# A change to a kernel

A Trainium2 kernel in raw Bass. Each change is traced through the code before it is run; then its result is given, and at the end why.

## The inputs

From the reference program:

~~~python
D_MODEL = 1024
BATCH = 1
SEQ = 1024
DEPTH = 1
CHUNK = 64
Q_BLOCK = 128
DIFF_HEADS = 4
DIFF_DH = 64
DIFF_QK_W = DIFF_HEADS * 2 * DIFF_DH
DIFF_V_W = DIFF_HEADS * 2 * DIFF_DH
GLA_HEADS = 4
GLA_DK = 64
GLA_DV = 128
GLA_QK_W = GLA_HEADS * GLA_DK
GLA_V_W = GLA_HEADS * GLA_DV
GLA_RANK = 16
GLA_GATE_NORM = 16.0
IN_WIDTHS = (DIFF_QK_W, DIFF_QK_W, DIFF_V_W,
             GLA_QK_W, GLA_QK_W, GLA_V_W, GLA_V_W, GLA_RANK,
             D_MODEL, D_MODEL)
IN_WIDTH = sum(IN_WIDTHS)
N_EXPERTS = 32
TOP_K = 4
D_FF = D_MODEL
SWIGLU_LIMIT = 7.0
SWIGLU_ALPHA = 1.702
MOE_BLOCK = 128
N_MOD = 6
EPS = 1e-6
kernel_name = 'hybrid_diffattn_gla_moe_block'
_drawn_inputs = setup_inputs
def setup_inputs(seed: int = 0) -> dict:
    key = jax.random.key(seed)
    ks = jax.random.split(key, 26)
    f32 = jnp.float32
    L, D, E, F = DEPTH, D_MODEL, N_EXPERTS, D_FF
    def nrm(k, shape, scale):
        return jax.random.normal(k, shape, f32) * scale
    return {
        'x': nrm(ks[0], (BATCH, SEQ, D), 1.0),
        'c': nrm(ks[1], (BATCH, D), 1.0),
        'w_ada': nrm(ks[2], (L, D, N_MOD * D), D ** -0.5),
        'b_ada': nrm(ks[3], (L, N_MOD * D), 0.02),
        'norm1_g': 1.0 + nrm(ks[4], (L, D), 0.1),
        'w_in': nrm(ks[5], (L, D, IN_WIDTH), D ** -0.5),
        'lambda_q1': nrm(ks[6], (L, DIFF_DH), 0.1),
        'lambda_k1': nrm(ks[7], (L, DIFF_DH), 0.1),
        'lambda_q2': nrm(ks[8], (L, DIFF_DH), 0.1),
        'lambda_k2': nrm(ks[9], (L, DIFF_DH), 0.1),
        'diff_norm_g': 1.0 + nrm(ks[10], (L, 2 * DIFF_DH), 0.1),
        'w_alpha_up': nrm(ks[11], (L, GLA_RANK, GLA_QK_W), GLA_RANK ** -0.5),
        'b_alpha': nrm(ks[12], (L, GLA_QK_W), 0.1),
        'gla_norm_g': 1.0 + nrm(ks[13], (L, GLA_DV), 0.1),
        'w_branch_diff': nrm(ks[14], (L, DIFF_V_W, D), DIFF_V_W ** -0.5),
        'w_branch_gla': nrm(ks[15], (L, GLA_V_W, D), GLA_V_W ** -0.5),
        'w_out': nrm(ks[16], (L, D, D), D ** -0.5),
        'norm2_g': 1.0 + nrm(ks[17], (L, D), 0.1),
        'w_router': nrm(ks[18], (L, D, E), D ** -0.5),
        'b_router': nrm(ks[19], (L, E), 0.01),
        'w_gate_up': nrm(ks[20], (L, E, D, 2 * F), D ** -0.5),
        'b_gate_up': nrm(ks[21], (L, E, 2 * F), 0.01),
        'w_down': nrm(ks[22], (L, E, F, D), F ** -0.5),
        'b_down': nrm(ks[23], (L, E, D), 0.01),
        'final_norm_g': 1.0 + nrm(ks[24], (D,), 0.1),
    }
def setup_inputs(seed=0):
    import zlib
    import numpy as np
    out = dict(_drawn_inputs(seed))
    spreads = {}
    factors = {'lambda_q1': 125.968,
     'lambda_k2': 142.472,
     'b_gate_up': 8.0,
     'b_down': 8.0,
     'lambda_k1': 5.047}
    for name, (base, spread) in spreads.items():
        noise = np.random.default_rng([zlib.crc32(name.encode()), seed]).standard_normal(out[name].shape)
        drawn = base * np.exp(spread * noise) if base else spread * noise
        out[name] = jnp.asarray(drawn.astype(out[name].dtype))
    for name, factor in factors.items():
        out[name] = (out[name] * factor).astype(out[name].dtype)
    return out
~~~

## The kernel

This version passes the check below. Parts that the changes do not touch are left out, as marked.

~~~python
import math
from contextlib import ExitStack
import concourse.bass as bass
from concourse import mybir
F32 = mybir.dt.float32
F32R = mybir.dt.float32r
I32 = mybir.dt.int32
U32 = mybir.dt.uint32
ALU = mybir.AluOpType
ACT = mybir.ActivationFunctionType
AX = mybir.AxisListType.X
P = 128
D = 1024
SEQ = 1024
KT = D // P
NT = SEQ // P
CHUNK = 64
HEADS = 4
DH = 64
DV = 128
RANK = 16
# ... lines 22 to 29 left out
N = 512
# ... lines 31 to 34 left out
LIST = SEQ
# ... lines 36 to 47 left out
    def __init__(self, eng, sem, base=0):
        self.eng, self.sem, self.base, self.n = eng, sem, base, 0
# ... lines 50 to 59 left out
def next_offset(nc):
    return -(-nc.sbuf_base // 32) * 32
# ... lines 62 to 65 left out
def phase_modulate(nc, m):
    sem, sb = m.sem, m.scoped
# ... lines 68 to 73 left out
    with ExitStack() as ctx:
# ... lines 75 to 78 left out
        part = sb(ctx, "part0", [P, 2, 2, N], F32)
# ... lines 80 to 141 left out
        def _(act):
# ... lines 143 to 159 left out
            for k in range(KT):
                act.wait_ge(turned, k + 1)
                act.activation(vt[:, k], pt[:, k % TURNED], ACT.Copy).then_inc(kept, 1)
            def high(k):
# ... lines 164 to 167 left out
                act.activation(m.hTH[:, k], vt[:, k], ACT.Copy).then_inc(hi_done, 1)
# ... lines 169 to 179 left out
        def _(pool):
# ... lines 181 to 188 left out
            pool.dma_start(m.lrT[RANK:RANK + 1, :], ones_row[:]).then_inc(ones_out, 16)
            pool.wait_ge(ones_out, 16)
        @block.vector
        def _(dve):
# ... lines 193 to 229 left out
            def low(k):
                dve.wait_ge(hi_done, k + 1)
                dve.tensor_tensor(m.hTL[:, k], vt[:, k], m.hTH[:, k].bitcast(F32), ALU.subtract).then_inc(lo_done, 1)
# ... lines 233 to 250 left out
        def _(pe):
# ... lines 252 to 259 left out
            def add_sums(h):
                pe.wait_ge(part_done, counts((h + 1) * KT)[1])
                for v in range(2):
                    for j in range(HALF):
                        ins = pe.matmul(pv[:, h, v * HALF + j:v * HALF + j + 1], part[:, h, v, j * P:(j + 1) * P], one[:], start=False, stop=(h == 1),
# ... lines 265 to 289 left out
def load_w_in(m, eng, q, done):
    w = m.w_in[0].rearrange("(k p) n -> p k n", p=P)
    eng.dma_start(m.win_raw[:, q % 2], w[:, :, W_IN_COLUMNS[q]:W_IN_COLUMNS[q] + N]).then_inc(done, 16)
UNITS = 8
CHUNKS = 6
SWISH = 3
def phase_project(nc, m):
    sem, sb = m.sem, m.scoped
    with ExitStack() as ctx:
        raw = m.win_raw
        wH = sb(ctx, "win_hi", [P, 2, KT, N], F32R)
        wL = sb(ctx, "win_lo", [P, 2, KT, N], F32R)
        outb = sb(ctx, "out_stage", [P, 4, N], F32)
        wada = sb(ctx, "wada_later", [P, 2, D], F32)
        part = sb(ctx, "part", [P, 2, D], F32)
        ones = sb(ctx, "ones_mod", [P, P], F32)
# ... lines 306 to 311 stand in the diff
        unit = sem("p_unit")
        evac = sem("p_evac")
# ... lines 314 to 328 left out
        def by_token(q):
            return q < 4
        @block.gpsimd
        def _(pool):
            for q in range(1, CHUNKS):
# ... lines 334 to 339 stand in the diff
                j, k = i // KT, i % KT
                sp.dma_start(wada[:, i % 2], m.w_ada[0, k * P:(k + 1) * P, (2 + j) * D:(3 + j) * D]).then_inc(wada_in[i % 2], 16)
# ... lines 342 to 345 left out
            for q in range(CHUNKS):
                for x in range(UNITS):
                    u = q * UNITS + x
# ... lines 349 to 355 left out
                    if by_token(q):
                        to = m.by_token[q, x * P:(x + 1) * P, :]
# ... lines 358 to 360 left out
            for i in range(4):
                sp.wait_ge(stored[i], 16 * 2 * CHUNKS)
        @block.scalar
        def _(act):
            def piece(q, k):
                if k == 0 and q:
                    act.wait_ge(raw_in[q % 2], 16 * ((q + 1) // 2))
                act.activation(wH[:, q % 2, k], raw[:, q % 2, k], ACT.Copy).then_inc(hi, 1)
            for k in range(KT):
                piece(0, k)
            for q in range(CHUNKS):
                for x in range(UNITS):
                    if q + 1 < CHUNKS:
                        if x == 0 and q:
                            act.wait_ge(unit, q * UNITS)
                        piece(q + 1, x)
                    act.wait_ge(unit, q * UNITS + x + 1)
# ... lines 378 to 380 left out
                        act.activation(outb[:, x % 4], ps[:, x % 4], ACT.Sigmoid).then_inc(sigm, 1)
                    else:
# ... lines 383 to 388 stand in the diff
                dve.wait_ge(hi, q * KT + k + 1)
                dve.tensor_tensor(wL[:, q % 2, k], raw[:, q % 2, k], wH[:, q % 2, k].bitcast(F32), ALU.subtract).then_inc(lo, 1)
            def vector_part(i):
                j, k = i // KT, i % KT
                dve.wait_ge(wada_in[i % 2], 16 * (i // 2 + 1))
                if k == 0:
                    ins = dve.tensor_scalar(part[:, j % 2], wada[:, i % 2], m.csil[:, k:k + 1], None, ALU.mult)
                else:
                    dve.wait_ge(part_done, i)
                    ins = dve.scalar_tensor_tensor(out=part[:, j % 2], in0=wada[:, i % 2], scalar=m.csil[:, k:k + 1], in1=part[:, j % 2], op0=ALU.mult, op1=ALU.add)
# ... lines 399 to 405 left out
            for q in range(CHUNKS):
                for x in range(UNITS):
                    u = q * UNITS + x
                    if q + 1 < CHUNKS:
# ... lines 410 to 414 left out
                            dve.wait_ge(bada_in, 32)
                        add_bias(u // KT - 1)
# ... lines 417 to 422 stand in the diff
        @block.tensor
        def _(pe):
            def broadcast(j):
# ... lines 426 to 428 left out
                for half in range(2):
                    ins = pe.matmul(pm[:, half], ones[:], part[:, j % 2, half * N:(half + 1) * N], start=True, stop=True)
                ins.then_inc(bcast_done, 1)
            pe.wait_ge(ones_set, 1)
            for q in range(CHUNKS):
                b = q % 2
                for x in range(UNITS):
                    u = q * UNITS + x
# ... lines 437 to 440 left out
                    for k in range(KT):
                        if x == 0:
                            pe.wait_ge(lo, q * KT + k + 1)
                        if by_token(q):
                            a = (m.hTH[:, k, x * P:(x + 1) * P], m.hTL[:, k, x * P:(x + 1) * P])
                            w = (wH[:, b, k], wL[:, b, k])
                        else:
                            mt, half = x // 2, x % 2
                            a = (wH[:, b, k, mt * P:(mt + 1) * P], wL[:, b, k, mt * P:(mt + 1) * P])
                            w = (m.hTH[:, k, half * N:(half + 1) * N], m.hTL[:, k, half * N:(half + 1) * N])
                        ins = three(pe, ps[:, x % 4], a, w, k == 0, k == KT - 1)
                    ins.then_inc(unit, 1)
def phase_attention(nc, m):
# ... lines 454 to 462 stand in the diff
        bias = sb(ctx, "a_bias", [P, 2, SEQ], F32)
        lam = sb(ctx, "a_lam", [P, 8], F32)
# ... lines 465 to 469 left out
        at = sb(ctx, "a_at", [P, SEQ], F32)
# ... lines 471 to 474 left out
        rank_raw = sb(ctx, "wr_raw", [P, KT, RANK], F32)
        rank_hi = sb(ctx, "wr_hi", [P, KT, RANK], F32R)
        rank_lo = sb(ctx, "wr_lo", [P, KT, RANK], F32R)
# ... lines 478 to 483 left out
        on = at[:].rearrange("p (b j n) -> p b j n", b=2, j=G)
# ... lines 485 to 489 left out
        head_in = [sem(f"a_head_in{i}") for i in range(2)]
# ... lines 491 to 507 left out
        rstd = sem("a_rstd")
        normed = sem("a_normed")
# ... lines 510 to 515 stand in the diff
        gate_lo = sem("a_gate_lo")
        rank_hi_done = sem("a_rank_hi")
        rank_lo_done = sem("a_rank_lo")
        gate_done = sem("a_gate_done")
        gate_out = sem("a_gate_out")
        gate_stored = sem("a_gate_stored")
        block = ctx.enter_context(nc.Block())
        U = 2 * NT
        PAIRS = HEADS // 2
        GROUPS = 4 * N // P
# ... lines 526 to 540 stand in the diff
        @block.sync
        def _(sp):
# ... lines 543 to 550 stand in the diff
                    sp.wait_ge(pv, U * i + (b + 1) * NT)
# ... lines 552 to 560 stand in the diff
            w = m.w_in[0].rearrange("(k p) n -> p k n", p=P)
            def load(g):
# ... lines 563 to 585 stand in the diff
                        pool.dma_start(m.lrT[0:RANK, i0 * N:(i0 + 1) * N], outb[0:RANK]).then_inc(gate_stored, 16)
            pool.wait_ge(gate_stored, 16 * PAIRS * PAIR_TILES)
        def of(b, i):
            return b * NT + i
        @block.tensor
        def _(pe):
            def score_of(i0, b, i):
# ... lines 593 to 599 stand in the diff
                    for c in range(0, L, N):
                        w = min(N, L - c)
                        ins = pe.matmul(pS[:, p, c:c + w], qT[r, b, i * P:(i + 1) * P], kT[r, b, c:c + w], start=True, stop=True)
                    ins.then_inc(score, 1)
            def turn_of(i0, b, i):
# ... lines 605 to 607 left out
                for c in range(i + 1):
                    ins = pe.transpose(pT[:, c * P:(c + 1) * P], at[:, c * P:(c + 1) * P], m.ident[:])
                ins.then_inc(turned, 1)
            def value_of(i0, b, i):
                u = of(b, i) + U * i0
                pe.wait_ge(aT_done, u + 2)
# ... lines 614 to 619 stand in the diff
            def gate_part(i0, k_, part):
                x = tile_at(i0, k_)
                u = gate_of(i0, k_)
                g, half = u // 2, u % 2
                if part == 0:
                    pe.wait_ge(gate_lo, g + 1)
                    pe.wait_ge(gate_out, x)
                for k in range(part * KT // 2, (part + 1) * KT // 2):
                    cols = slice(half * N, (half + 1) * N)
                    ins = three(pe, pG[:], (wH[:, g % 2, k], wL[:, g % 2, k]), (m.hTH[:, k, cols], m.hTL[:, k, cols]), k == 0, k == KT - 1)
                if part:
# ... lines 631 to 637 stand in the diff
                ins.then_inc(gate_done, 1)
            def turn_out(i0, g):
                pe.wait_ge(normed, U // G * i0 + g + 1)
                pe.wait_ge(lo, U // G * i0 + g + 1)
# ... lines 642 to 644 left out
            pe.sem_inc(biased, 2)
            pe.sem_inc(kept_done, 1)
# ... lines 647 to 674 stand in the diff
        def _(dve):
            v = Count(dve, vec)
# ... lines 677 to 688 left out
            def lambda_ready():
                v = Count(dve, lam_ready)
                dve.wait_ge(lame_done, 1)
# ... lines 692 to 697 stand in the diff
                                  wH[:, g % 2].bitcast(F32).rearrange("p k n -> p (k n)"), ALU.subtract).then_inc(gate_lo, 1)
            def rank_low():
                dve.wait_ge(rank_hi_done, 1)
                dve.tensor_tensor(rank_lo[:], rank_raw[:], rank_hi[:].bitcast(F32), ALU.subtract).then_inc(rank_lo_done, 1)
            start = v.n
            def body(i0):
# ... lines 704 to 715 left out
                def mix_of(b, i):
# ... lines 717 to 723 left out
                    v.step(dve.tensor_scalar(at[:, 0:L], pr[:, s, 0, 0:L], ri[:, s, 0:1], None, ALU.mult))
                    dve.scalar_tensor_tensor(out=at[:, 0:L], in0=pr[:, s, 1, 0:L], scalar=ri[:, s, 1:2], in1=at[:, 0:L],
# ... lines 726 to 730 left out
                def norm_of(g):
                    dve.wait_ge(rstd, i0 + 1)
                    dve.wait_ge(turned_o, U // G * i0 + g + 1)
                    units = slice(g * G, (g + 1) * G)
                    dve.tensor_tensor(on[:, g % 2], kept[:, units], nrm[:, 2, units].unsqueeze(2).to_broadcast([P, G, DV]), ALU.mult).then_inc(normed, 1)
                def low_of(g):
                    dve.wait_ge(hi, U // G * i0 + g + 1)
                    per = NT // G
                    at_ = (slice(None), 2 * i0 + g // per, slice(g % per * G * P, (g % per + 1) * G * P))
                    dve.scalar_tensor_tensor(out=m.aTL[at_], in0=pQ[:].rearrange("p j n -> p (j n)"), scalar=m.cols[:, 0:1],
                                             in1=m.aTH[at_].bitcast(F32), op0=ALU.mult, op1=ALU.subtract).then_inc(lo, 1)
                seq = [(b, i) for b in range(2) for i in range(NT)]
                def low_behind(k):
                    u = gate_of(i0, k)
                    if u % 2 and u // 2 + 1 < GROUPS:
                        gate_low(u // 2 + 1)
                for n in range(U + 1):
# ... lines 748 to 751 left out
                    if n >= 2:
                        keep(*seq[n - 2])
# ... lines 754 to 773 stand in the diff
            head_pairs(dve, body)
# ... lines 775 to 795 stand in the diff
            def body(i0):
                def exp_of(b, i):
# ... lines 798 to 804 left out
                def copy_of(b, i):
# ... lines 806 to 808 left out
                    act.activation(aT[:, 0:(i + 1) * P], pT[:, 0:(i + 1) * P], ACT.Copy).then_inc(aT_done, 1)
# ... lines 810 to 814 left out
                def high_of(g):
                    act.wait_ge(turned_o, U // G * i0 + g + 3)
                    per = NT // G
# ... lines 818 to 823 stand in the diff
                    if n < U:
                        exp_of(*seq[n])
                    if i0 == 0 and n == 0:
                        act.wait_ge(lam_done, 4)
# ... lines 828 to 837 stand in the diff
                square_of(*seq[U - 1])
                act.wait_ge(sumsq, U * i0 + U + 1)
# ... lines 840 to 851 stand in the diff
def phase_gla(nc, m):
    sem, sb = m.sem, m.scoped
    HALF = NT // 2
    with ExitStack() as ctx:
# ... lines 856 to 858 left out
        lr = sb(ctx, "g_lr", [RANK + 1, SEQ], F32)
        wup = sb(ctx, "g_wup", [RANK + 1, 256], F32)
# ... lines 861 to 894 left out
        v_in = [sem(f"g_v_in{i}") for i in range(2)]
# ... lines 896 to 920 left out
        lo = sem("g_lo")
# ... lines 922 to 934 left out
        def _(sp):
            sp.dma_start(lr[:], m.lrT[:, :]).then_inc(once_in, 16)
            sp.dma_start(bd[:], m.b_down[0]).then_inc(bd_in, 16)
            def load(t, b):
                sp.dma_start(qk[:, b].rearrange("p a n -> p (a n)"), m.by_token[1, t * P:(t + 1) * P, :]).then_inc(tile_in[b], 16)
            def load_v(t, b):
                rows = slice(t * P, (t + 1) * P)
                sp.dma_start(gv[:, b].rearrange("p h n -> p (h n)"), m.by_token[2, rows, :]).then_inc(v_in[b], 16)
                sp.dma_start(gr[:, b], m.by_token[3, rows, :]).then_inc(v_in[b], 16)
# ... lines 944 to 981 left out
        def _(pe):
# ... lines 983 to 1006 left out
            def within(t, b):
                pe.wait_ge(v_in[b], 16 * (t - b) + 32)
# ... lines 1009 to 1012 left out
            def between(t, b, j):
                rows = slice(j * CHUNK, (j + 1) * CHUNK)
# ... lines 1015 to 1022 left out
            def turn_out(t):
                pe.wait_ge(normed, t + 1)
                if t >= 2:
                    pe.wait_ge(lo, t - 1)
# ... lines 1027 to 1053 left out
        def _(act):
# ... lines 1055 to 1072 left out
            def copy_turned(a, b):
                act.wait_ge(turned, a + 1)
                act.activation(qsT[:, b], pT[:], ACT.Copy).then_inc(qsT_done, 1)
# ... lines 1076 to 1079 left out
            def high(t):
                act.wait_ge(turned_o, t + 1)
                act.activation(m.gTH[:, :, t * P:(t + 1) * P], pQ[t % 2][:].rearrange("p a n -> p (a n)").rearrange("p (h n) -> p h n", h=HEADS),
                               ACT.Copy, scale=m.cols[:, 1:2]).then_inc(hi, 1)
# ... lines 1084 to 1090 left out
            act.dma_start(wup[0:RANK], m.w_alpha_up[0]).then_inc(wup_in, 16)
            act.dma_start(wup[RANK:RANK + 1], m.b_alpha).then_inc(wup_in, 16)
            act.sem_inc(summed, 2)
            act.wait_ge(bd_gated, 1)
            for j in range(2):
                act.activation(bd3[j * NE:(j + 1) * NE], bd[:], ACT.Copy).then_inc(bd_hi, 1)
# ... lines 1097 to 1104 left out
        def _(dve):
# ... lines 1106 to 1112 left out
            dve.tensor_tensor(bd3[2 * NE:3 * NE], bd[:], bd3[0:NE].bitcast(F32), ALU.subtract).then_inc(bd_lo, 1)
            def log_alpha(j):
                ts = FIRST[j]
                dve.wait_ge(soft_done, j + 1)
                dve.scalar_tensor_tensor(out=la[:, ts], in0=z_of(ts), scalar=0.0, in1=za[:, ts], op0=ALU.min, op1=ALU.subtract).then_inc(la_done, 1)
# ... lines 1118 to 1136 left out
            def gate(t, b):
                dve.wait_ge(squared, t + 1)
                dve.wait_ge(v_in[b], 16 * (t - b) + 32)
# ... lines 1140 to 1147 left out
            def low(t):
                dve.wait_ge(hi, t + 1)
                cols = slice(t * P, (t + 1) * P)
                dve.scalar_tensor_tensor(out=m.gTL[:, :, cols],
                                         in0=pQ[t % 2][:].rearrange("p a n -> p (a n)").rearrange("p (h n) -> p h n", h=HEADS), scalar=m.cols[:, 1:2],
                                         in1=m.gTH[:, :, cols].bitcast(F32), op0=ALU.mult, op1=ALU.subtract).then_inc(lo, 1)
# ... lines 1154 to 1177 left out
def phase_merge(nc, m):
    sem, sb = m.sem, m.scoped
    with ExitStack() as ctx:
        raw = m.wb_raw
        wH = sb(ctx, "wb_hi", [P, 2, 2 * HEADS, P], F32R)
        wL = sb(ctx, "wb_lo", [P, 2, 2 * HEADS, P], F32R)
        gate = sb(ctx, "gate_in", [P, 2, 2, SEQ], F32)
# ... lines 1185 to 1188 left out
        gate_in = [sem(f"b_gate_in{i}") for i in range(2)]
# ... lines 1190 to 1195 left out
        lo = sem("b_lo")
# ... lines 1197 to 1213 left out
        def _(sp):
            sp.sem_inc(wlo, 2)
            sp.sem_inc(lo, 4)
            for b in range(2):
                sp.sem_inc(raw_in[b], 32)
            def gates(q, b):
                sp.wait_ge(lo, 2 * q + 2)
                for j in range(2):
                    sp.dma_start(gate[:, b, j], m.gatesT.rearrange("(j a) r n -> j (a r) n", j=2)[j, bass.ds(q * P, P), :]).then_inc(gate_in[b], 16)
# ... lines 1223 to 1234 left out
        def _(act):
            act.sem_inc(unit, 4)
            def weights(q, b):
                act.wait_ge(raw_in[b], 16 * (q - b) + 32)
                act.wait_ge(unit, 2 * q + 2)
                act.activation(wH[:, b].rearrange("p k n -> p (k n)"), raw[:, b].rearrange("p j k n -> p (j k n)"), ACT.Copy).then_inc(whi, 1)
            def rest(q, b):
                act.wait_ge(gate_in[b], 16 * (q - b) + 32)
                act.activation(gate[:, b], gate[:, b], ACT.Sigmoid).then_inc(gate_on, 1)
                for half in range(2):
                    u = 2 * q + half
                    act.wait_ge(summed, u + 1)
                    act.activation(m.mTH[:, bass.ds(q, 1), half * N:(half + 1) * N].rearrange("p a n -> p (a n)"), mg[:, half], ACT.Copy).then_inc(hi, 1)
            tiles_ahead(act, weights, rest)
        @block.vector
        def _(dve):
            def weights(q, b):
                dve.wait_ge(whi, q + 1)
                dve.tensor_tensor(wL[:, b].rearrange("p k n -> p (k n)"), raw[:, b].rearrange("p j k n -> p (j k n)"),
                                  wH[:, b].bitcast(F32).rearrange("p k n -> p (k n)"), ALU.subtract).then_inc(wlo, 1)
            def rest(q, b):
                dve.wait_ge(gate_on, q + 1)
                for half in range(2):
# ... lines 1258 to 1266 left out
                    dve.tensor_tensor(m.mTL[to].rearrange("p a n -> p (a n)"), mg[:, half], m.mTH[to].bitcast(F32).rearrange("p a n -> p (a n)"), ALU.subtract).then_inc(lo, 1)
# ... lines 1268 to 1283 left out
def routing_tiles(m, ctx, name, rank_ps=None):
    r, sb, sem = Memory(), m.scoped, m.sem
# ... lines 1286 to 1293 left out
    r.at = sb(ctx, name + "_at", [P, TOPK, NE], F32)
# ... lines 1295 to 1313 left out
def select_experts(dve, v, m, r, t, n):
# ... lines 1315 to 1318 left out
    dve.tensor_scalar(r.sh[:, b], r.top[:, b, 0:TOPK], r.top[:, b, 0:1], None, ALU.subtract).then_inc(r.shifted, 1)
# ... lines 1320 to 1367 left out
def keep_weights(dve, v, m, r, t, n):
# ... lines 1369 to 1372 left out
    dve.tensor_tensor(low, r.ps[0:NE, 1], high.bitcast(F32), ALU.subtract).then_inc(r.wc_kept, 1)
# ... lines 1374 to 1394 left out
OUT_AHEAD = 2
RANK_K, TURN_H_K, LOGIT_K = 1, 4, 7
def phase_out(nc, m):
    sem, sb = m.sem, m.scoped
    with ExitStack() as ctx:
        more = sb(ctx, "wo_raw", [P, 4 - OUT_AHEAD, D], F32)
        raw = [m.wo_ahead[:, k] if k < OUT_AHEAD else more[:, k - OUT_AHEAD] for k in range(4)]
        wH = sb(ctx, "wo_hi", [P, KT, D], F32R)
        wL = sb(ctx, "wo_lo", [P, KT, D], F32R)
# ... lines 1404 to 1446 left out
        def _(sp):
            for k in range(KT):
# ... lines 1449 to 1453 left out
                sp.dma_start(raw[k % 4], m.w_out[0, k * P:(k + 1) * P, :]).then_inc(raw_in[k % 4], 16)
# ... lines 1455 to 1458 left out
            for t in range(NT):
                rows = slice(t * P, (t + 1) * P)
                if t == 0:
                    sp.wait_ge(zeroed, 1)
                sp.dma_start(m.y_sum[rows, :].rearrange("p (a n) -> p a n", a=4), zeros).then_inc(zero_out, 16)
# ... lines 1464 to 1466 left out
                sp.dma_start(m.x2[rows, :], x2[:, t % 2]).then_inc(stored[t % 2], 16)
# ... lines 1468 to 1470 left out
                sp.dma_start(m.h2[rows, :], h2[:, t % 2]).then_inc(stored[t % 2], 16)
# ... lines 1472 to 1475 left out
        def _(act):
            for k in range(KT):
                act.wait_ge(raw_in[k % 4], 16 * (k // 4 + 1))
                act.activation(wH[:, k], raw[k % 4], ACT.Copy).then_inc(whi, 1)
            def turned_out(t):
# ... lines 1481 to 1483 left out
                act.activation(h2T[:], pT[:], ACT.Copy).then_inc(h2T_done, 1)
# ... lines 1485 to 1519 left out
        def _(dve):
            v = Count(dve, r.vec)
            for k in range(KT):
                dve.wait_ge(whi, k + 1)
                dve.tensor_tensor(wL[:, k], raw[k % 4], wH[:, k].bitcast(F32), ALU.subtract).then_inc(wlo, 1)
# ... lines 1525 to 1561 left out
        def _(pe):
            def product(t):
                if t >= 2:
                    pe.wait_ge(resid, t - 1)
                rows = slice(t * P, (t + 1) * P)
# ... lines 1567 to 1609 left out
def phase_route(nc, m):
    sem, sb = m.sem, m.scoped
    ROWS = MAX_ROUNDS + 2
    PIECES = KT // 2
    with ExitStack() as ctx:
# ... lines 1615 to 1701 left out
        def _(dve):
# ... lines 1703 to 1742 left out
            at = rid[0:1, :]
# ... lines 1744 to 1788 left out
def gu_high(act, m, b, j):
    act.activation(m.gu_hi[:, b, 2 * j:2 * j + 2], m.gu_raw[:, b, 2 * j:2 * j + 2].rearrange("p k g n -> p k (g n)"), ACT.Copy).then_inc(m.gu_hi_done, 1)
def gu_low(dve, m, b, j):
    dve.tensor_tensor(m.gu_lo[:, b, 2 * j:2 * j + 2], m.gu_raw[:, b, 2 * j:2 * j + 2].rearrange("p k g n -> p k (g n)"),
                      m.gu_hi[:, b, 2 * j:2 * j + 2].bitcast(F32), ALU.subtract).then_inc(m.gu_lo_done, 1)
# ... lines 1794 to 1796 left out
def phase_experts(nc, m):
    sem, sb = m.sem, m.scoped
    KD = FC // P
    QG = 4
    with ExitStack() as ctx:
# ... lines 1802 to 1805 left out
        xg, rows = m.xg, m.rows
# ... lines 1807 to 1965 left out
        def _(pool):
            def fetch(r):
                at = entry(pool, r, 1, NE * LIST - P)
# ... lines 1969 to 1975 left out
            def add_rows(s, part, done):
                pool.indirect_dma_start(out=m.y_sum[:, :], out_offset=bass.IndirectOffsetOnAxis(ap=dest[0:part.stop - part.start, 0, s, 0:1].bitcast(U32), axis=0),
                                        in_=ys[part, s], in_offset=None, compute_op=ALU.add).then_inc(done, 16)
# ... lines 1979 to 1995 left out
            pool.tensor_copy(dest[:, 1], rows[:, :, 1:3]).then_inc(dest_kept, 1)
# ... lines 1997 to 2003 left out
            def body(r, U, two, first):
# ... lines 2005 to 2012 left out
                pool.tensor_copy(dest[:, 1], rows[:, :, 1:3]).then_inc(dest_kept, 1)
# ... lines 2014 to 2132 left out
        def _(act):
# ... lines 2134 to 2138 left out
            def dn_piece(r, c, j):
# ... lines 2140 to 2142 left out
                act.activation(dn_hi[:, b, j], dn_raw[:, b, j], ACT.Copy).then_inc(dn_hi_done, 1)
            def stage_x(r, i):
                count = 4 * r + i
                act.wait_ge(x_turned, count + 1)
                act.activation(xT[:, 1 - i // 2, 4 * (i % 2):4 * (i % 2) + 4].rearrange("p k n -> p (k n)"), p_xt[:], ACT.Copy).then_inc(xT_done, 1)
            def spill(n, parity):
                act.wait_ge(hidden, n + 3)
                act.wait_ge(with_bias, n + 1)
                act.activation(low[:], p_gu[BOTTOM, parity], ACT.Copy).then_inc(low_out, 1)
# ... lines 2152 to 2162 left out
            def high_x_of(half):
                k = slice(half * (KT // 2), (half + 1) * (KT // 2))
                act.activation(x_hi[:, k], xT[:, 0, k], ACT.Copy).then_inc(x_hi_done, 1)
# ... lines 2166 to 2168 left out
            def high_x1(r, turned=None):
                act.wait_ge(xT_done, turned or 4 * r + 3)
                act.activation(x_both[:, :, TOP], xT[:, 1, :, TOP], ACT.Copy).then_inc(x1_hi_done, 1)
            def high_a(n, s=0):
                act.wait_ge(a_turned, n + 1)
                act.wait_ge(dn_done, n + 2)
                if s:
                    at_ = p_at[:, 0:FC].rearrange("p (k n) -> p k n", n=P)
                    act.activation(a_hi[:, :, TOP], at_[:, :, TOP], ACT.Copy).then_inc(a_hi_done, 1)
                else:
                    act.activation(a_hi[:].rearrange("p k n -> p (k n)"), p_at[:, 0:FC], ACT.Copy).then_inc(a_hi_done, 1)
            def evacuate(n, s, done, count, kept):
# ... lines 2181 to 2184 left out
                act.activation(ys[:, s], p_dn[:, s], ACT.Copy, scale=dest[:, 0, s, 1:2].bitcast(F32)).then_inc(y_out, 1)
# ... lines 2186 to 2188 left out
            for s in range(SLOTS):
                for half in range(2):
                    act.wait_ge(x_turned, 2 * s + half + 1)
                    act.activation(xT[:, s, 4 * half:4 * half + 4].rearrange("p k n -> p (k n)"), p_dn[:, s, half * N:(half + 1) * N], ACT.Copy).then_inc(xT_done, 1)
# ... lines 2193 to 2287 left out
        def _(dve):
# ... lines 2289 to 2292 left out
            def dn_piece(count, c, j):
                b = c % 2
                dve.wait_ge(dn_hi_done, count + 1)
                dve.tensor_tensor(dn_lo[:, b, j], dn_raw[:, b, j], dn_hi[:, b, j].bitcast(F32), ALU.subtract).then_inc(dn_lo_done, 1)
# ... lines 2297 to 2318 left out
            def low_x1(r):
                dve.wait_ge(x1_hi_done, r + 1)
                dve.tensor_tensor(x_both[:, :, BOTTOM], xT[:, 1, :, BOTTOM], x_both[:, :, TOP].bitcast(F32), ALU.subtract).then_inc(x1_lo_done, 1)
            def low_x(r, half):
                k = slice(half * (KT // 2), (half + 1) * (KT // 2))
                dve.wait_ge(x_hi_done, 2 * r + half + 1)
                dve.tensor_tensor(x_lo[:, k], xT[:, 0, k], x_hi[:, k].bitcast(F32), ALU.subtract).then_inc(x_lo_done, 1)
            def low_a(n, s=0):
                dve.wait_ge(a_hi_done, n + 1)
                if s:
                    at_ = p_at[:, 0:FC].rearrange("p (k n) -> p k n", n=P)
                    dve.tensor_tensor(a_hi[:, :, BOTTOM], at_[:, :, TOP], a_hi[:, :, TOP].bitcast(F32), ALU.subtract).then_inc(a_lo_done, 1)
                    return
                dve.tensor_tensor(a_lo[:].rearrange("p k n -> p (k n)"), p_at[:, 0:FC], a_hi[:].rearrange("p k n -> p (k n)").bitcast(F32),
                                  ALU.subtract).then_inc(a_lo_done, 1)
# ... lines 2334 to 2401 left out
    k, sem = Memory(), m.sem
# ... lines 2403 to 2406 left out
        return nc.alloc_sbuf_tensor_at(name, shape, dt, offset=at)
# ... lines 2408 to 2421 left out
    k.to = m.scoped(ctx, "c_to", [P, 1], F32)
# ... lines 2423 to 2489 left out
def combine_scalar(act, m, k):
    act.wait_ge(k.bd_in, 16)
    act.activation(k.bd3, k.bd, ACT.Copy).then_inc(k.bd_done, 1)
    for half in range(2):
        cols = slice(half * N, (half + 1) * N)
        act.wait_ge(k.last_gated, half + 1)
        act.activation(k.y_hi[:, cols], k.last[:, cols], ACT.Copy).then_inc(k.last_hi, 1)
# ... lines 2497 to 2501 left out
def combine_vector(dve, m, k, dest):
# ... lines 2503 to 2510 left out
    def last_low(half):
        cols = slice(half * N, (half + 1) * N)
        dve.wait_ge(k.last_hi, half + 1)
        dve.tensor_tensor(k.y_lo[:, cols], k.last[:, cols], k.y_hi[:, cols].bitcast(F32), ALU.subtract).then_inc(k.last_lo, 1)
# ... lines 2515 to 2544 left out
def build(nc, x, c, w_ada, b_ada, norm1_g, w_in, lambda_q1, lambda_k1, lambda_q2, lambda_k2, diff_norm_g, w_alpha_up, b_alpha,
          gla_norm_g, w_branch_diff, w_branch_gla, w_out, norm2_g, w_router, b_router, w_gate_up, b_gate_up, w_down, b_down,
          final_norm_g, out):
    with ExitStack() as ctx:
        m = Memory()
        m.x, m.c_, m.w_ada, m.b_ada, m.norm1_g, m.w_in = x, c, w_ada, b_ada, norm1_g, w_in
# ... lines 2551 to 2557 left out
        m.by_token = dram("proj_by_token", [4, SEQ, N])
        m.qkT = dram("qk_transposed", [2, N, SEQ])
        m.gatesT = dram("gates_transposed", [4, N, SEQ])
        m.lrT = dram("low_rank_transposed", [RANK + 1, SEQ])
# ... lines 2562 to 2569 left out
        def sem(name):
            phase_sems.append(nc.alloc_semaphore(name))
            return phase_sems[-1]
# ... lines 2573 to 2576 left out
        m.sem = sem
        m.scoped = lambda c, name, shape, dt: c.enter_context(nc.sbuf_tensor(name, shape, dt))
        m.psum = lambda c, name, shape: c.enter_context(nc.psum_tensor(name, shape, F32))
        sb = lambda name, shape, dt: m.scoped(ctx, name, shape, dt)
# ... lines 2581 to 2590 left out
        with ExitStack() as merged:
            with ExitStack() as scope:
                with ExitStack() as normed:
# ... lines 2594 to 2599 stand in the diff
                        phase_project(nc, m)
                        end_phase()
# ... lines 2602 to 2609 left out
                m.wb_raw = ahead.enter_context(nc.sbuf_tensor("wb_raw", [P, 2, 2, HEADS, P], F32, side="right"))
# ... lines 2611 to 2632 left out
        with ExitStack() as raw:
            m.raw_at = next_offset(nc)
            m.gu_raw = m.scoped(raw, "gu_raw", [P, 2, KT, 2, FC], F32)
            m.dn_raw = m.scoped(raw, "dn_raw", [P, 2, FC // P, D], F32)
            m.gu_bias_at = next_offset(nc)
            m.gu_bias = m.scoped(raw, "gu_bias", [P, 2, 2, FC], F32)
            m.bias_hl = m.scoped(raw, "bias_hi_lo", [P, FF], F32R)
            m.pick_of = m.scoped(raw, "round_expert", [P, 64], F32)
# ... lines 2641 to 2681 left out
~~~

## The check

Each version is built for the chip and then run in the instruction-level simulator with its race detector on. The run must end, and the outputs must be finite and agree with the reference within bounds. A version can fail by a data race, a semaphore race, a deadlock, NaN or inf, wrong values, a read of memory that it has not written, or a refusal by the build. The simulator fills memory that was never written with NaN and refuses most reads of bytes that still belong to an earlier tile. The race detector takes semaphore waits and drains, with what follows from them, as order. Queue order serves between TensorE's matmuls and transposes, except in the row-tile case below; on another engine it does not order a compute instruction's write after an earlier compute instruction's read, whatever the distance. It also counts as data races, when nothing orders them, two engines on one PSUM bank and 32-partition quadrant, reads included; two matmuls from different row tiles of one tiling mode into one bank and quadrant; and two Pool instructions in which different Q7 cores both read or both write the same 16 partitions, the cores being counted from each operand's start partition. A wait on an engine's compute instruction covers its earlier compute instructions. Most reads of SBUF or PSUM bytes last written under another tensor's name are refused, padding included.

## Change 1, to the kernel above

~~~diff
--- before.py
+++ after.py
@@ -306,6 +306,9 @@
         ps = m.psum(ctx, "ps1", [P, 4, N])
         pm = m.psum(ctx, "pm", [P, 2, N])
         g2 = wada[:, 0]
+        gate_raw, gate_hi, gate_lo = m.wg_raw[:], m.wg_hi[:, 0], m.wg_lo[:, 0]
+        gate_in = sem("p_gate_in")
+        gate_hi_done = sem("p_gate_hi")
         raw_in = [sem(f"p_raw_in{i}") for i in range(2)]
         hi = sem("p_hi")
         lo = sem("p_lo")
@@ -334,6 +337,9 @@
                 if q >= 2:
                     pool.wait_ge(lo, (q - 1) * KT)
                 load_w_in(m, pool, q, raw_in[q % 2])
+            pool.wait_ge(lo, (CHUNKS - 1) * KT)
+            col = 6 * N + RANK
+            pool.dma_start(gate_raw, m.w_in[0].rearrange("(k p) n -> p k n", p=P)[:, :, col:col + P]).then_inc(gate_in, 16)
         @block.sync
         def _(sp):
             def load_part(i):
@@ -383,6 +389,9 @@
                         if q == SWISH + 1 and x == 0:
                             act.wait_ge(evac, q * UNITS)
                         act.activation(outb[:, x % 4], ps[:, x % 4], ACT.Copy).then_inc(evac, 1)
+                    if (q, x) == (CHUNKS - 1, UNITS // 2):
+                        act.wait_ge(gate_in, 16)
+                        act.activation(gate_hi, gate_raw, ACT.Copy).then_inc(gate_hi_done, 1)
         @block.vector
         def _(dve):
             def piece(q, k):
@@ -417,6 +426,8 @@
                     if q == SWISH:
                         dve.wait_ge(sigm, x + 1)
                         dve.tensor_tensor(outb[:, x % 4], ps[:, x % 4], outb[:, x % 4], ALU.mult).then_inc(evac, 1)
+            dve.wait_ge(gate_hi_done, 1)
+            dve.tensor_tensor(gate_lo, gate_raw, gate_hi.bitcast(F32), ALU.subtract)
             dve.wait_ge(g2_in, 16)
             dve.wait_ge(mod_done, BLOCKS)
             dve.scalar_tensor_tensor(out=vector_of(2), in0=vector_of(2), scalar=1.0, in1=g2, op0=ALU.add, op1=ALU.mult)
@@ -454,9 +465,8 @@
     sem, sb = m.sem, m.scoped
     G = 4
     with ExitStack() as ctx:
-        raw = sb(ctx, "wg_raw", [P, KT, P], F32)
-        wH = sb(ctx, "wg_hi", [P, 2, KT, P], F32R)
-        wL = sb(ctx, "wg_lo", [P, 2, KT, P], F32R)
+        raw, wH, wL = m.wg_raw, m.wg_hi, m.wg_lo
+        sb(ctx, "wg_held", [P, 5 * KT * P], F32)
         qT = sb(ctx, "a_qT", [P, 2, SEQ], F32)
         kT = sb(ctx, "a_kT", [P, 2, SEQ], F32)
         vh = sb(ctx, "a_v", [P, 2, NT, DV], F32)
@@ -510,6 +520,7 @@
         turned_o = sem("a_turned_o")
         hi = sem("a_hi")
         lo = sem("a_lo")
+        v_in = [sem(f"a_v_in{i}") for i in range(2)]
         gate_in = sem("a_gate_in")
         rank_in = sem("a_rank_in")
         gate_hi = sem("a_gate_hi")
@@ -526,15 +537,18 @@
         PAIR_TILES = U + 1
         BARE = (6, 10, 14)
         FILLED = [n for n in range(U) if n not in BARE]
-        LOW_RANK = len(FILLED)
-        TAIL = [LOW_RANK + 1 + j for j in range(len(BARE))]
+        AHEAD = (1, 0)
+        LOW_RANK = [len(FILLED) + a for a in AHEAD]
+        TAIL = [list(range(LOW_RANK[i0] + 1, PAIR_TILES)) for i0 in range(PAIRS)]
+        def fill_of(i0, n):
+            return AHEAD[i0] + FILLED.index(n)
         def tile_at(i0, k):
             return PAIR_TILES * i0 + k
         def gate_of(i0, k):
-            return U * i0 + (k if k < LOW_RANK else k - 1)
+            return U * i0 + (k if k < LOW_RANK[i0] else k - 1)
         def place_of(u):
-            k = u % U
-            return tile_at(u // U, k if k < LOW_RANK else k + 1)
+            i0, k = u // U, u % U
+            return tile_at(i0, k if k < LOW_RANK[i0] else k + 1)
         def head_pairs(eng, body):
             for i in range(PAIRS):
                 body(i)
@@ -543,8 +557,6 @@
             def lambdas():
                 for j, w in enumerate((m.lambda_q1, m.lambda_k1, m.lambda_q2, m.lambda_k2)):
                     sp.dma_start(lam4[:, j], w.to_broadcast([P, DH])).then_inc(once_in, 16)
-                sp.wait_ge(gate_in, 16)
-                sp.wait_ge(rank_in, 16)
             sp.sem_inc(pv, U)
             def body(i):
                 for b in range(2):
@@ -552,9 +564,12 @@
                     rows = slice((2 * i + b) * P, (2 * i + b + 1) * P)
                     sp.dma_start(qT[:, b], m.qkT[0, rows, :]).then_inc(head_in[b], 16)
                     sp.dma_start(kT[:, b], m.qkT[1, rows, :]).then_inc(head_in[b], 16)
-                    sp.dma_start(vh[:, b], m.by_token[0].rearrange("(t p) n -> p t n", p=P)[:, :, rows]).then_inc(head_in[b], 16)
                     if i == 0 and b == 0:
                         lambdas()
+                    sp.dma_start(vh[:, b], m.by_token[0].rearrange("(t p) n -> p t n", p=P)[:, :, rows]).then_inc(v_in[b], 16)
+                    if i == 0 and b == 0:
+                        sp.wait_ge(gate_in, 16)
+                        sp.wait_ge(rank_in, 16)
             head_pairs(sp, body)
         @block.gpsimd
         def _(pool):
@@ -563,23 +578,21 @@
                 col = 6 * N + RANK + g * P
                 pool.dma_start(raw[:], w[:, :, col:col + P]).then_inc(gate_in, 16)
             pool.iota(disti, [[1, SEQ]], base=-(SEQ - P), channel_multiplier=-1).then_inc(dist_done, 1)
-            load(0)
+            load(1)
             pool.dma_start(rank_raw[:], w[:, :, 6 * N:6 * N + RANK]).then_inc(rank_in, 16)
             pool.wait_ge(bias_done, 2)
             tail = bias[0:CHUNK, :, SEQ - CHUNK:SEQ]
             pool.memset(tail, MASKED).then_inc(bias_done, 1)
-            pool.wait_ge(gate_lo, 1)
-            load(1)
             for i0 in range(PAIRS):
                 for k in range(PAIR_TILES):
                     x = tile_at(i0, k)
                     u = gate_of(i0, k)
                     g = u // 2
-                    if k != LOW_RANK and u % 2 == 0 and 2 <= g + 1 < GROUPS:
+                    if k != LOW_RANK[i0] and u % 2 == 0 and 2 <= g + 1 < GROUPS:
                         pool.wait_ge(gate_lo, g + 1)
                         load(g + 1)
                     pool.wait_ge(gate_out, x + 1)
-                    if k != LOW_RANK:
+                    if k != LOW_RANK[i0]:
                         to = m.gatesT.rearrange("a r n -> (a r) n")[g * P:(g + 1) * P, u % 2 * N:(u % 2 + 1) * N]
                         pool.dma_start(to, outb[:]).then_inc(gate_stored, 16)
                     else:
@@ -593,7 +606,7 @@
                 u = of(b, i) + U * i0
                 L = (i + 1) * P
                 if i == 0:
-                    pe.wait_ge(head_in[b], 48 * (i0 + 1))
+                    pe.wait_ge(head_in[b], 32 * (i0 + 1))
                 pe.wait_ge(biased, 2 * u + 2)
                 for p in range(2):
                     r = slice(p * DH, (p + 1) * DH)
@@ -614,6 +627,8 @@
                 pe.wait_ge(kept_done, u + 1)
                 if b == 0 and i == 0:
                     pe.wait_ge(lo, U // G * i0 + 1)
+                if i == 0:
+                    pe.wait_ge(v_in[b], 16 * (i0 + 1))
                 for c in range(i + 1):
                     ins = pe.matmul(pO[:, 0], aT[:, c * P:(c + 1) * P], vh[:, b, c], start=(c == 0), stop=(c == i))
                 ins.then_inc(pv, 1)
@@ -631,7 +646,7 @@
                     ins.then_inc(gate_done, 1)
             def low_rank(i0):
                 pe.wait_ge(rank_lo_done, 1)
-                pe.wait_ge(gate_out, tile_at(i0, LOW_RANK))
+                pe.wait_ge(gate_out, tile_at(i0, LOW_RANK[i0]))
                 cols = slice(i0 * N, (i0 + 1) * N)
                 for k in range(KT):
                     ins = three(pe, pG[0:RANK], (rank_hi[:, k], rank_lo[:, k]), (m.hTH[:, k, cols], m.hTL[:, k, cols]), k == 0, k == KT - 1)
@@ -647,28 +662,34 @@
             pe.sem_inc(lo, 1)
             def body(i0):
                 seq = [(b, i) for b in range(2) for i in range(NT)]
+                for k in range(AHEAD[i0]):
+                    for part in range(2):
+                        gate_part(i0, k, part)
                 for n in range(U + 1):
                     if n < U:
                         score_of(i0, *seq[n])
                     if n in FILLED:
-                        gate_part(i0, FILLED.index(n), 0)
+                        gate_part(i0, fill_of(i0, n), 0)
                     if n >= 1:
                         turn_of(i0, *seq[n - 1])
                     if n in FILLED:
-                        gate_part(i0, FILLED.index(n), 1)
+                        gate_part(i0, fill_of(i0, n), 1)
                     if n == U:
                         low_rank(i0)
                     if n >= 1:
                         value_of(i0, *seq[n - 1])
+                tail = TAIL[i0]
                 for part in range(2):
-                    gate_part(i0, TAIL[0], part)
+                    gate_part(i0, tail[0], part)
                 turn_out(i0, 0)
-                gate_part(i0, TAIL[1], 0)
+                gate_part(i0, tail[1], 0)
                 turn_out(i0, 1)
-                gate_part(i0, TAIL[1], 1)
-                gate_part(i0, TAIL[2], 0)
+                gate_part(i0, tail[1], 1)
+                if len(tail) > 2:
+                    gate_part(i0, tail[2], 0)
                 turn_out(i0, 2)
-                gate_part(i0, TAIL[2], 1)
+                if len(tail) > 2:
+                    gate_part(i0, tail[2], 1)
                 turn_out(i0, 3)
             head_pairs(pe, body)
         @block.vector
@@ -692,6 +713,7 @@
                 v.step(dve.tensor_tensor(lam[:, 4:5], lam[:, 3:4], lam[:, 2:3], ALU.subtract))
                 v.step(dve.tensor_scalar(lam[:, 5:6], lam[:, 4:5], -LAMBDA_INIT, None, ALU.add))
             dve.wait_ge(bias_done, 3)
+            dve.sem_inc(gate_lo, 1)
             def gate_low(g):
                 dve.wait_ge(gate_hi, g + 1)
                 dve.tensor_tensor(wL[:, g % 2].rearrange("p k n -> p (k n)"), raw[:].rearrange("p k n -> p (k n)"),
@@ -754,20 +776,19 @@
                     if n < U:
                         bias_of(*seq[n])
                     if i0 == 0 and n == 0:
-                        gate_low(0)
                         lambdas()
                     if i0 == 0 and n == 2:
                         rank_low()
                     if n in FILLED:
-                        low_behind(FILLED.index(n))
+                        low_behind(fill_of(i0, n))
                 keep(*seq[U - 1])
                 for g in range(U // G + 1):
                     if g < U // G:
                         norm_of(g)
                     if g >= 1:
                         low_of(g - 1)
-                    if g < len(TAIL):
-                        low_behind(TAIL[g])
+                    if g < len(TAIL[i0]):
+                        low_behind(TAIL[i0][g])
                 v.step(dve.tensor_scalar(bias[:], bias[:], 2.0 ** (-16.0 / HEADS), None, ALU.mult))
                 assert v.n == PER, v.n
             PER = 3 * U + 1
@@ -775,21 +796,25 @@
         @block.scalar
         def _(act):
             def gate_high(g):
-                act.wait_ge(gate_in, 16 * (g + 1))
+                act.wait_ge(gate_in, 16 * g)
                 if g >= 2:
                     act.wait_ge(gate_done, place_of(2 * g - 3) + 1)
                 act.activation(wH[:, g % 2].rearrange("p k n -> p (k n)"), raw[:].rearrange("p k n -> p (k n)"), ACT.Copy).then_inc(gate_hi, 1)
-            def gate_evacuate(i0, k):
+            def gate_out_of(i0, k):
                 x = tile_at(i0, k)
                 act.wait_ge(gate_done, x + 1)
                 if x:
                     act.wait_ge(gate_stored, 16 * x)
-                r = slice(0, RANK if k == LOW_RANK else P)
+                r = slice(0, RANK if k == LOW_RANK[i0] else P)
                 act.activation(outb[r], pG[r], ACT.Copy).then_inc(gate_out, 1)
+            def next_high(i0, k):
                 u = gate_of(i0, k)
-                if k != LOW_RANK and u % 2 == 0 and u // 2 + 1 < GROUPS:
+                if k != LOW_RANK[i0] and u % 2 == 0 and u // 2 + 1 < GROUPS:
                     gate_high(u // 2 + 1)
-            gate_high(0)
+            def gate_evacuate(i0, k):
+                gate_out_of(i0, k)
+                next_high(i0, k)
+            act.sem_inc(gate_hi, 1)
             act.sem_inc(aT_done, 1)
             act.sem_inc(turned, 1)
             act.sem_inc(turned_o, 2)
@@ -818,6 +843,8 @@
                     to = m.aTH[:, 2 * i0 + g // per, g % per * G * P:(g % per + 1) * G * P]
                     act.activation(to, pQ[:].rearrange("p j n -> p (j n)"), ACT.Copy, scale=m.cols[:, 0:1]).then_inc(hi, 1)
                 seq = [(b, i) for b in range(2) for i in range(NT)]
+                for k in range(AHEAD[i0]):
+                    gate_out_of(i0, k)
                 for n in range(U + 1):
                     if n >= 1:
                         copy_of(*seq[n - 1])
@@ -828,10 +855,13 @@
                         act.activation(lam[:, 2:4], lam[:, 0:2], ACT.Exp).then_inc(lame_done, 1)
                     if n >= 2:
                         square_of(*seq[n - 2])
+                    if n == 0:
+                        for k in range(AHEAD[i0]):
+                            next_high(i0, k)
                     if n in FILLED:
-                        gate_evacuate(i0, FILLED.index(n))
+                        gate_evacuate(i0, fill_of(i0, n))
                     if n == U:
-                        gate_evacuate(i0, LOW_RANK)
+                        gate_evacuate(i0, LOW_RANK[i0])
                     if i0 == 0 and n == 1:
                         act.wait_ge(rank_in, 16)
                         act.activation(rank_hi[:], rank_raw[:], ACT.Copy).then_inc(rank_hi_done, 1)
@@ -840,12 +870,14 @@
                 act.activation(nrm[:, 1], nrm[:, 0], ACT.Ln, scale=1.0 / DV, bias=m.eps[:, 0:1]).then_inc(logd, 1)
                 act.wait_ge(logd, i0 + 1)
                 act.activation(nrm[:, 2], nrm[:, 1], ACT.Exp, scale=-0.5).then_inc(rstd, 1)
-                gate_evacuate(i0, TAIL[0])
+                tail = TAIL[i0]
+                gate_evacuate(i0, tail[0])
                 high_of(0)
                 high_of(1)
-                gate_evacuate(i0, TAIL[1])
+                gate_evacuate(i0, tail[1])
                 high_of(2)
-                gate_evacuate(i0, TAIL[2])
+                if len(tail) > 2:
+                    gate_evacuate(i0, tail[2])
                 high_of(3)
             act.sem_inc(sumsq, 1)
             head_pairs(act, body)
@@ -2594,6 +2626,10 @@
                     m.hTH = m.scoped(normed, "hT_hi", [P, KT, SEQ], F32R)
                     m.hTL = m.scoped(normed, "hT_lo", [P, KT, SEQ], F32R)
                     with ExitStack() as first:
+                        at = next_offset(nc)
+                        m.wg_raw = nc.alloc_sbuf_tensor_at("wg_raw", [P, KT, P], F32, offset=at)
+                        m.wg_hi = nc.alloc_sbuf_tensor_at("wg_hi", [P, 2, KT, P], F32R, offset=at + KT * P * 4)
+                        m.wg_lo = nc.alloc_sbuf_tensor_at("wg_lo", [P, 2, KT, P], F32R, offset=at + 3 * KT * P * 4)
                         m.win_raw = m.scoped(first, "win_raw", [P, 2, KT, N], F32)
                         phase_modulate(nc, m)
                         end_phase()
~~~

### Trace

1. Hunks in order.
   - Project header: views `gate_raw`, `gate_hi`, `gate_lo` of `m.wg_raw` and slot 0 of `m.wg_hi`, `m.wg_lo`, plus two semaphores.
   - Project Pool: one more DMA behind `lo`.
   - Project Scalar: a copy to `gate_hi` at (5, 4).
   - Project Vector: a subtract to `gate_lo` at the end.
   - Attention header: three tensors become shared ones, with `wg_held` reserving space; new `v_in[2]`.
   - Tile arithmetic: `AHEAD`, with `LOW_RANK` and `TAIL` per pair.
   - SP: `vh` goes on `v_in`, and the lambda loads and two waits move.
   - Pool: `load(1)` replaces `load(0)`.
   - PE: score wait 48 becomes 32, value waits on `v_in`, one gate tile runs ahead, tails vary in length.
   - Vector: `sem_inc(gate_lo, 1)` replaces `gate_low(0)`.
   - Scalar: `sem_inc(gate_hi, 1)` replaces `gate_high(0)`, and evacuation is split in two.
   - Build: three tensors at fixed offsets ahead of `win_raw`.

2. Do the new tensors overlap `win_raw` harmfully? If the fixed allocation leaves the base alone, `win_raw` starts at `at`. Its slots are 8·512·4 = 16384 bytes each: slot 0 is 0–16383, slot 1 is 16384–32767. `wg_raw` is 0–4095, `wg_hi` slot 0 is 4096–8191, slot 1 is 8192–12287, `wg_lo` slot 0 is 12288–16383, slot 1 is 16384–20479. All three views used in project lie in slot 0, whose last user is q = 4. If the base moves instead, nothing overlaps.

3. Is q = 4 finished before the overlay? Pool runs `pool.wait_ge(lo, (CHUNKS - 1) * KT)`, which is 40. Each Vector `piece` adds 1 to `lo`, so 40 means pieces q = 0..4 are done; each had waited on `hi`, so the Scalar reads are done too. The DMA writes 0–4095 after that. Scalar writes 4096–8191 after `gate_in` 16, and Vector writes 12288–16383 after `gate_hi_done` 1. Chunk 5 is in slot 1, untouched by all three.

4. Can that chain block? `lo` reaches 40 while unit q = 3, x = 7 is handled, because pieces run one chunk ahead. Pool's q = 5 load waits only for 32. Scalar reaches `act.wait_ge(gate_in, 16)` at q = 5, x = 4, well later. No cycle forms.

5. Operands: source `[:, :, col:col + P]` is [128, 8, 128] with col = 6·512+16, the column of old `load(0)`. `gate_raw`, `gate_hi`, `gate_lo` are all [128, 8, 128]; fp32 in, fp32r out, start partition 0. The last subtract has no increment. The printed last line of that Vector program, writing `vector_of(2)`, has none either, and both fall to the end of the block and `end_phase()`, whose body is left out.

6. Do the bytes survive into attention? `sb(ctx, "wg_held", [P, 5 * KT * P], F32)` takes 20480 bytes, the sum of the three removed tensors, and comes first in the phase. With `first` closed, the base is back after `hT_lo`, where `at` was taken. Lines 2602 to 2609 are left out, so an allocation between cannot be excluded; none is printed. `wg_held` is neither written nor read, so the last writer of slot 0 in hi and lo stays `wg_hi` and `wg_lo`. Slot 1 of each was last written as `win_raw` or not at all; it is read only after `gate_high(1)` and `gate_low(1)` write it. The attention phase does not grow.

7. Tile numbers: U = 16, GROUPS = 16, FILLED has 13 entries (0–5, 7–9, 11–13, 15). Pair 0: ahead k = 0, filled k = 1..13, low rank 14, tail [15, 16]. Pair 1: filled 0..12, low rank 13, tail [14, 15, 16]. Both give 17 tiles. `gate_of` yields 0..15 and 16..31 with no gap, and `place_of` inverts it.

8. Group 0: PE's ahead tile waits `gate_lo` 1, supplied by `dve.sem_inc(gate_lo, 1)`, and `gate_out` 0. Could `gate_low(1)` meet that wait instead? It is later on the same engine and needs `gate_hi` 2, so the first increment is always earlier. `act.sem_inc(gate_hi, 1)` stands likewise before `gate_high(1)`. The weights themselves come from the phase before.

9. First trips. Scalar `gate_out_of(0, 0)` waits `gate_done` 1 and writes `outb`. Might `outb` still overlie bias scratch whose declaration is left out? `gate_done` 1 follows `gate_lo` 1, and that follows `dve.wait_ge(bias_done, 3)`, so the setup counted there is over. At n = 0 PE scores (needs `head_in[0]` 32, from qT and kT), then tile k = 1 waits `gate_out` 1, already given. Scalar does the exponentials and the lambda Exp, then `next_high(0, 0)`: `gate_high(1)`, waiting `gate_in` 16 from `load(1)`. Vector does `lambdas()` before `low_behind(1)`, whose `gate_low(1)` waits `gate_hi` 2. Scalar's Exp needs only `lam_done` from the lambdas, so neither waits on the other in a circle.

10. Does `gate_in` now count right? `load(g)` is the g-th load, and `gate_high(g)` waits 16·g. `load(2)` at k = 2 waits `gate_lo` 2, meaning group 1 has left `raw`. `load(1)` has no wait, but `raw` was last read in project.

11. Middle trip: n = 13 is k = 12, u = 12, so Pool loads 7 after `gate_lo` 7 (`gate_low(6)` at k = 11). `gate_high(7)` waits `gate_done` place_of(11)+1 = 12: group 5's second half has left slot 1. `gate_low(7)` follows at n = 15, k = 13. Low rank at n = 16 waits `gate_out` 14, given by k = 13.

12. Tail of pair 0: Scalar's evacuation of k = 15 (u = 14) triggers `gate_high(8)`: Pool loads 8 after `gate_lo` 8, and `gate_done` 14 is met. PE: tile 15, `turn_out(0)`, tile 16 first half (`gate_out` 16), `turn_out(1)`, tile 16 second half, `turn_out(2)`, `turn_out(3)`. Scalar: 15, high 0, high 1, 16, high 2, high 3. Vector at g = 1: norm 1, low 0, then `gate_low(8)` with `gate_hi` 9 already coming. `turn_out(2)` needs `lo` 3, i.e. `low_of(1)` at g = 2, needing `high_of(1)`, needing `turn_out(1)`. It unwinds.

13. Pair 1: tile x = 17, g = 8 waits `gate_lo` 9 = 1 + 8 calls, and `gate_out` 17. k = 12 is u = 28, triggering `gate_high(15)`; `gate_low(15)` comes at tail g = 0 behind k = 14 (u = 29). PE's tile k = 15 (g = 15) waits `gate_lo` 16, which is met. The last `gate_stored` wait is 16·34, matching 34 stores.

14. Split of `head_in`: pair 1's loads for b = 0 wait `pv` 24, so all eight values of b = 0 are done and with them its scores; the `vh` overwrite is covered too. `value_of` waits `v_in[b]` 16·(i0+1) at i = 0, and later i are covered. SP's moved waits on `gate_in` and `rank_in` depend on Pool DMAs that wait on nothing. PE's first score needs only loads issued before them.

15. Weighing: no fault is met on the printed lines. The riskiest new access is the write of the gate weights over `win_raw` slot 0 and their reading in attention. It is closed by `pool.wait_ge(lo, (CHUNKS - 1) * KT)` and by `wg_held` coming first. What remains is the left-out lines 2602–2609 and the allocator's treatment of fixed offsets. The forecast is that the version passes.

Verdict before the run: it passes the check (chance of passing: 83 in 100).

### Result

The version passed the check. It also gave the right result on a Trainium2 chip.

## Why change 1 passed

A near version read memory that it had not written, or went out of bounds:

~~~text
RuntimeError: Attempt to read data for sbuf tensor wg_hi (id: 43) accessed memory that's potentially conflicting with
  - first_gate_hi_445 (line 310, 
~~~

From that version to this one (the hunks that bear on the fault; 2 others are left out):

~~~diff
--- before.py
+++ after.py
@@ -307,7 +307,5 @@
         pm = m.psum(ctx, "pm", [P, 2, N])
         g2 = wada[:, 0]
-        gate_raw = nc.alloc_sbuf_tensor_at("first_gate_raw", [P, KT, P], F32, offset=m.win_at)
-        gate_hi = nc.alloc_sbuf_tensor_at("first_gate_hi", [P, KT, P], F32R, offset=m.win_at + KT * P * 4)
-        gate_lo = nc.alloc_sbuf_tensor_at("first_gate_lo", [P, KT, P], F32R, offset=m.win_at + 3 * KT * P * 4)
+        gate_raw, gate_hi, gate_lo = m.wg_raw[:], m.wg_hi[:, 0], m.wg_lo[:, 0]
         gate_in = sem("p_gate_in")
         gate_hi_done = sem("p_gate_hi")
@@ -394,5 +392,5 @@
                     if (q, x) == (CHUNKS - 1, UNITS // 2):
                         act.wait_ge(gate_in, 16)
-                        act.activation(gate_hi[:], gate_raw[:], ACT.Copy).then_inc(gate_hi_done, 1)
+                        act.activation(gate_hi, gate_raw, ACT.Copy).then_inc(gate_hi_done, 1)
         @block.vector
         def _(dve):
@@ -468,7 +466,6 @@
     G = 4
     with ExitStack() as ctx:
-        raw = sb(ctx, "wg_raw", [P, KT, P], F32)
-        wH = sb(ctx, "wg_hi", [P, 2, KT, P], F32R)
-        wL = sb(ctx, "wg_lo", [P, 2, KT, P], F32R)
+        raw, wH, wL = m.wg_raw, m.wg_hi, m.wg_lo
+        sb(ctx, "wg_held", [P, 5 * KT * P], F32)
         qT = sb(ctx, "a_qT", [P, 2, SEQ], F32)
         kT = sb(ctx, "a_kT", [P, 2, SEQ], F32)
@@ -2630,5 +2627,8 @@
                     m.hTL = m.scoped(normed, "hT_lo", [P, KT, SEQ], F32R)
                     with ExitStack() as first:
-                        m.win_at = next_offset(nc)
+                        at = next_offset(nc)
+                        m.wg_raw = nc.alloc_sbuf_tensor_at("wg_raw", [P, KT, P], F32, offset=at)
+                        m.wg_hi = nc.alloc_sbuf_tensor_at("wg_hi", [P, 2, KT, P], F32R, offset=at + KT * P * 4)
+                        m.wg_lo = nc.alloc_sbuf_tensor_at("wg_lo", [P, 2, KT, P], F32R, offset=at + 3 * KT * P * 4)
                         m.win_raw = m.scoped(first, "win_raw", [P, 2, KT, N], F32)
                         phase_modulate(nc, m)
~~~

The easiest place to break is the handover of the group 0 gate weights. They are written while projection runs and read in attention with no load in between: `load(0)`, `gate_high(0)` and `gate_low(0)` are gone. The checker refuses most reads of SBUF or PSUM bytes last written under another tensor's name, even when address and data are right.

This version keeps one name from write to read. `gate_raw, gate_hi, gate_lo = m.wg_raw[:], m.wg_hi[:, 0], m.wg_lo[:, 0]` gives the writer views, and `raw, wH, wL = m.wg_raw, m.wg_hi, m.wg_lo` hands attention the same tensors. `sb(ctx, "wg_held", [P, 5 * KT * P], F32)` reserves their 20480 bytes per partition without writing them.

The near version wrote `first_gate_hi` at the same distance from its base, then read those bytes through a separately allocated `wg_hi`. Its message names exactly this pair. That refusal is about names; the near version on a chip is not run.

The overlay on `win_raw` slot 0 is held by `pool.wait_ge(lo, (CHUNKS - 1) * KT)`: at 40 the reads of chunks 0 to 4 are done, and chunk 5 sits in slot 1. `gate_in` and `gate_hi_done` order the copy and the subtract. In attention, slot 1 of `wH` and `wL` is rewritten by `gate_high(1)` and `gate_low(1)` before its first read.

The trace in hindsight. The forecast was right. Step 6 decided it: group 0's last writer "stays `wg_hi` and `wg_lo`", the very names the near version lost. Step 3 closed the overlay with the count of 40. The byte ranges, the low-rank tiles 14 and 13, `gate_lo` 9 and 16, and the 34 stores all recount. Step 6 rested on left-out lines between the phases, step 5 on the unseen body of `end_phase()`, and step 4 on the left-out Vector loop that calls `piece`. The pass shows that nothing there broke the handover in the simulator, and the chip result was right too. Which of step 2's two layouts the allocator chose is not shown, though the step covered both.

To carry over. When a change prepares data in one phase for a later phase's buffer, check that writer and reader use the same tensor name as well as the same bytes, that the space stays reserved in between, and that the last reads of whatever lay there are waited for.
